# Stick-breaking attention sums moved to split f32r matmuls with overlaid score buffers, and the RMS-norm square sums for two norms gathered on the Pool engine

A Trainium2 kernel in raw Bass, reviewed for correctness before it was run.

## The reference

~~~python
import jax, jax.numpy as jnp
from jax import lax
import numpy as np
D_MODEL = 1024
BATCH = 1
SEQ = 512
DEPTH = 2
ATT_HEAD_DIM = 64
ATT_DIM = D_MODEL // 2
ATT_HEADS = ATT_DIM // ATT_HEAD_DIM
Q_BLOCK = 128
CONV_DIM = D_MODEL // 2
CONV_WIDTH = 3
POOL_WINDOWS = (2, 4, 8, 16)
N_POOL_GROUPS = len(POOL_WINDOWS)
POOL_DIM = D_MODEL // 2
POOL_GROUP_DIM = POOL_DIM // N_POOL_GROUPS
N_BRANCHES = 3
BRANCH_DIM = D_MODEL // 2
IN_COLS = 3 * ATT_DIM + 3 * CONV_DIM + POOL_DIM + N_BRANCHES * D_MODEL
PEER_HEADS = 8
N_KEYS = 128
N_EXPERTS = N_KEYS * N_KEYS
PEER_QUERY_DIM = 256
PEER_HALF_DIM = PEER_QUERY_DIM // 2
PEER_TOPK = 16
PEER_TOKEN_CHUNK = 128
PLE_DIM = 256
RMS_EPS = 1e-6
kernel_name = "hybrid_stickbreak_conv_pool_peer"
def rmsnorm(x, g):
    xf = x.astype(jnp.float32)
    y = xf * lax.rsqrt(jnp.mean(xf * xf, axis=-1, keepdims=True) + RMS_EPS)
    return (y * g.astype(jnp.float32)).astype(x.dtype)
def stick_breaking_attention(q, k, v):
    b, h, s, dh = q.shape
    nb = s // Q_BLOCK
    scale = dh ** -0.5
    q_blocks = q.reshape(b, h, nb, Q_BLOCK, dh).transpose(2, 0, 1, 3, 4)
    k_pos = jnp.arange(s)
    def block(args):
        blk, q_blk = args
        q_pos = blk * Q_BLOCK + jnp.arange(Q_BLOCK)
        mask = k_pos[None, :] < q_pos[:, None]
        z = jnp.einsum('bhqd,bhkd->bhqk', q_blk, k).astype(jnp.float32) * scale
        log_beta = jax.nn.log_sigmoid(z)
        log_stay = jnp.where(mask, jax.nn.log_sigmoid(-z), 0.0)
        log_remain = lax.cumsum(log_stay, axis=3, reverse=True) - log_stay
        w = jnp.where(mask, jnp.exp(log_beta + log_remain), 0.0)
        return jnp.einsum('bhqk,bhkd->bhqd', w.astype(v.dtype), v)
    out = lax.map(block, (jnp.arange(nb), q_blocks))
    return out.transpose(1, 2, 0, 3, 4).reshape(b, h, s, dh)
def causal_short_conv(u, w):
    s = u.shape[1]
    up = jnp.pad(u, ((0, 0), (CONV_WIDTH - 1, 0), (0, 0)))
    return sum(w[j] * up[:, j:j + s] for j in range(CONV_WIDTH))
def causal_pool_mixer(u, pool_w):
    s = u.shape[1]
    pos = jnp.arange(s)
    outs = []
    for gi, win in enumerate(POOL_WINDOWS):
        ug = u[..., gi * POOL_GROUP_DIM:(gi + 1) * POOL_GROUP_DIM].astype(jnp.float32)
        cs = jnp.cumsum(ug, axis=1)
        shifted = jnp.pad(cs, ((0, 0), (win, 0), (0, 0)))[:, :s]
        count = jnp.minimum(pos + 1, win).astype(jnp.float32)
        pooled = (cs - shifted) / count[None, :, None] - ug
        outs.append(jnp.einsum('bsc,cd->bsd', pooled.astype(u.dtype), pool_w[gi]))
    return jnp.concatenate(outs, axis=-1)
def peer_ffn(xn, w_query, sub_keys, expert_u, expert_v):
    b, s, d = xn.shape
    q = jnp.einsum('bsd,dn->bsn', xn, w_query).reshape(b, s, PEER_HEADS, 2, PEER_HALF_DIM)
    scores = jnp.einsum('bshpc,hpkc->bshpk', q, sub_keys).astype(jnp.float32)
    half_vals, half_idx = lax.top_k(scores, PEER_TOPK)
    cand_vals = (half_vals[..., 0, :, None] + half_vals[..., 1, None, :]).reshape(
        b, s, PEER_HEADS, PEER_TOPK * PEER_TOPK)
    cand_idx = (half_idx[..., 0, :, None] * N_KEYS + half_idx[..., 1, None, :]).reshape(
        b, s, PEER_HEADS, PEER_TOPK * PEER_TOPK)
    top_vals, top_pos = lax.top_k(cand_vals, PEER_TOPK)
    expert_idx = jnp.take_along_axis(cand_idx, top_pos, axis=-1)
    gates = jax.nn.softmax(top_vals, axis=-1)
    n_chunks = (b * s) // PEER_TOKEN_CHUNK
    n_sel = PEER_HEADS * PEER_TOPK
    xc = xn.reshape(n_chunks, PEER_TOKEN_CHUNK, d)
    ic = expert_idx.reshape(n_chunks, PEER_TOKEN_CHUNK, n_sel)
    gc = gates.reshape(n_chunks, PEER_TOKEN_CHUNK, n_sel).astype(xn.dtype)
    def chunk(args):
        x_t, i_t, g_t = args
        u = jnp.take(expert_u, i_t, axis=0)
        act = jax.nn.gelu(jnp.einsum('ted,td->te', u, x_t)) * g_t
        return jnp.einsum('te,ted->td', act, jnp.take(expert_v, i_t, axis=0))
    return lax.map(chunk, (xc, ic, gc)).reshape(b, s, d)
def setup_inputs(seed: int = 0) -> dict:
    key = jax.random.key(seed)
    ks = jax.random.split(key, 20)
    def nrm(k, shape, scale):
        return jax.random.normal(k, shape, jnp.float32) * scale
    return {
        "x": nrm(ks[0], (BATCH, SEQ, D_MODEL), 1.0),
        "p": nrm(ks[1], (DEPTH, BATCH, SEQ, PLE_DIM), 1.0),
        "norm_mix": 1.0 + nrm(ks[2], (DEPTH, D_MODEL), 0.02),
        "w_in": nrm(ks[3], (DEPTH, D_MODEL, IN_COLS), D_MODEL ** -0.5),
        "q_norm": 1.0 + nrm(ks[4], (DEPTH, ATT_HEAD_DIM), 0.02),
        "k_norm": 1.0 + nrm(ks[5], (DEPTH, ATT_HEAD_DIM), 0.02),
        "conv_w": nrm(ks[6], (DEPTH, CONV_WIDTH, CONV_DIM), CONV_WIDTH ** -0.5),
        "pool_w": nrm(ks[7], (DEPTH, N_POOL_GROUPS, POOL_GROUP_DIM, POOL_GROUP_DIM), POOL_GROUP_DIM ** -0.5),
        "pool_scale": 1.0 + nrm(ks[8], (DEPTH, POOL_DIM), 0.02),
        "w_branch": nrm(ks[9], (DEPTH, N_BRANCHES, BRANCH_DIM, D_MODEL), BRANCH_DIM ** -0.5),
        "w_out": nrm(ks[10], (DEPTH, D_MODEL, D_MODEL), D_MODEL ** -0.5),
        "norm_ffn": 1.0 + nrm(ks[11], (DEPTH, D_MODEL), 0.02),
        "w_query": nrm(ks[12], (DEPTH, D_MODEL, PEER_HEADS * PEER_QUERY_DIM), D_MODEL ** -0.5),
        "sub_keys": nrm(ks[13], (DEPTH, PEER_HEADS, 2, N_KEYS, PEER_HALF_DIM), PEER_HALF_DIM ** -0.5),
        "expert_u": nrm(ks[14], (DEPTH, N_EXPERTS, D_MODEL), D_MODEL ** -0.5),
        "expert_v": nrm(ks[15], (DEPTH, N_EXPERTS, D_MODEL), PEER_HEADS ** -0.5),
        "norm_ple": 1.0 + nrm(ks[16], (DEPTH, D_MODEL), 0.02),
        "w_ple_gate": nrm(ks[17], (DEPTH, D_MODEL, D_MODEL), D_MODEL ** -0.5),
        "w_ple_proj": nrm(ks[18], (DEPTH, PLE_DIM, D_MODEL), PLE_DIM ** -0.5),
    }
def reference(x, p, norm_mix, w_in, q_norm, k_norm, conv_w, pool_w, pool_scale, w_branch,
              w_out, norm_ffn, w_query, sub_keys, expert_u, expert_v, norm_ple,
              w_ple_gate, w_ple_proj):
    b, s, _ = x.shape
    splits = np.cumsum([ATT_DIM, ATT_DIM, ATT_DIM, CONV_DIM, CONV_DIM, CONV_DIM, POOL_DIM])
    h = x
    for i in range(DEPTH):
        xn = rmsnorm(h, norm_mix[i])
        proj = jnp.einsum('bsd,dn->bsn', xn, w_in[i])
        q, k, v, cb, cc, cu, pu, gate_logits = jnp.split(proj, splits, axis=-1)
        def heads(t):
            return t.reshape(b, s, ATT_HEADS, ATT_HEAD_DIM).transpose(0, 2, 1, 3)
        qh = rmsnorm(heads(q), q_norm[i])
        kh = rmsnorm(heads(k), k_norm[i])
        att = stick_breaking_attention(qh, kh, heads(v))
        att = att.transpose(0, 2, 1, 3).reshape(b, s, ATT_DIM)
        conv = cb * causal_short_conv(cc * cu, conv_w[i])
        pool = causal_pool_mixer(pu, pool_w[i]) * pool_scale[i]
        branches = jnp.stack([att, conv, pool], axis=2)
        branch_d = jnp.einsum('bsjc,jcd->bsjd', branches, w_branch[i])
        gates = jax.nn.sigmoid(gate_logits.reshape(b, s, N_BRANCHES, D_MODEL))
        mixed = jnp.sum(gates * branch_d, axis=2)
        h = h + jnp.einsum('bsd,de->bse', mixed, w_out[i])
        h = h + peer_ffn(rmsnorm(h, norm_ffn[i]), w_query[i], sub_keys[i], expert_u[i], expert_v[i])
        ple_gate = jax.nn.sigmoid(jnp.einsum('bsd,de->bse', rmsnorm(h, norm_ple[i]), w_ple_gate[i]))
        h = h + ple_gate * jnp.einsum('bsr,rd->bsd', p[i], w_ple_proj[i])
    return h
_drawn_inputs = setup_inputs
def setup_inputs(seed=0):
    import zlib
    import numpy as np
    out = dict(_drawn_inputs(seed))
    spreads = {}
    factors = {'q_norm': 4.365, 'k_norm': 4.07, 'pool_scale': 2.696, 'norm_ple': 32.829}
    for name, (base, spread) in spreads.items():
        noise = np.random.default_rng([zlib.crc32(name.encode()), seed]).standard_normal(out[name].shape)
        drawn = base * np.exp(spread * noise) if base else spread * noise
        out[name] = __import__('jax').numpy.asarray(drawn.astype(out[name].dtype))
    for name, factor in factors.items():
        out[name] = (out[name] * factor).astype(out[name].dtype)
    return out
~~~

## The kernel before

This version passed the check below.

Parts that the change does not touch are left out, as marked.

~~~python
import concourse.bass as bass
from concourse import mybir
from contextlib import ExitStack, contextmanager
P = 128
D, SEQ, DEPTH = 1024, 512, 2
DC = D // P
DH, SCALE_ROOT = 64, 8.0
NBLK = SEQ // P
PAIRS = 4
GROUPS = 4
NB = 3
HP, NK, TOPK = 16, 128, 16
PH = HP // 2
SLOTS = PH * TOPK
EPS = 1e-6
RING, RAW, AHEAD = 8, 4, 4
EG = 4
NG = NK // EG
MT = 3
M = MT * P
N_MIX = 0
N_GATE = N_MIX + 8 * PAIRS
N_BR = N_GATE + NB * DC
N_OUT = N_BR + NB * DC // 2
N_QRY = N_OUT + DC
N_U = N_QRY + HP
N_V = N_U + NK
N_PT = N_V + NK
N_PLE = N_PT + 4
T = N_PLE + DC
assert T % RING == 0 and N_U % RING == 4 and N_V % RING == 4
EARLY = 15
LAST_E = 2 * (EARLY - 1)
X_ODD = N_U + EARLY * EG
X_END = X_ODD + 12 * (EARLY - 1)
assert X_END + 7 * EG == N_PT and NG == 2 * EARLY + 2
TURNS = ((12, 8), (12, 19), (8, 29))
HOT_E, POOL_E, LOOP_E, LAST_T = 32, 76, 68, 116
V_MIX = 0
V_BR = V_MIX + 8 * PAIRS
V_OUT = V_BR + NB * DC
V_QRY = V_OUT + DC
V_PA = V_QRY + HP
V_ADD = V_PA + DC // 2
V_PB = V_ADD + DC
V_ALL = V_PB + DC // 2
A_U = NB * DC
A_PLE = A_U + NK
A_ALL = A_PLE + DC
assert V_ALL % 4 == 0
C_GAIN = 0
C_QG = C_GAIN + DEPTH * 3 * DC
C_KG = C_QG + DEPTH
C_CW = C_KG + DEPTH
C_PS = C_CW + DEPTH * GROUPS * 3
C_WIN = C_PS + DEPTH * GROUPS
C_CNT = C_WIN + GROUPS
C_EPS = C_CNT + GROUPS * 16
C_QEPS = C_EPS + 1
NVEC = C_QEPS + 1
TB = 32
NTB = M // TB
QUADS = M // 4
assert TB // 4 == DC and HOT_E + 2 * NTB == 56
DVE_LAYER, DVE_PAIR, DVE_TURN = 197, 11, 2
LOWEST = -3.0e38
class Steps:
    def __init__(self, eng, sem, passed):
        self.eng, self.sem, self.base, self.k, self.passed = eng, sem, 0, 0, passed
    def link(self, ins, apart=False):
        self.k += 1
        ins.then_inc(self.sem, 1)
# ... lines 73 to 83 left out
def trunk_kernel(nc, xT, stream, keys, vec, out):
    f32, f32r, u32 = mybir.dt.float32, mybir.dt.float32r, mybir.dt.uint32
    ALU, ACT, AX = mybir.AluOpType, mybir.ActivationFunctionType, mybir.AxisListType
    gate_table = nc.dram_tensor("gate_table", (NTB, P, NK * TB), f32, kind="Internal").ap()
    early = nc.dram_tensor("early", (P, NK, SEQ), f32, kind="Internal").ap()
# ... lines 89 to 96 left out
    KB = 1024
    o_h, o_c, o_raw, o_ring, o_x = area(16 * KB), area(4 * KB), area(16 * KB), area(64 * KB), area(32 * KB)
    o_r, o_t, o_b = area(32 * KB), area(19 * KB), area(24 * KB)
    assert top[0] <= 229368, top[0]
    hT = sb("hT", o_h, [P, DC, SEQ])
    ident = sb("ident", o_c, [P, P])
    ones = sb("ones", o_c + 512, [P, P])
    headones = sb("headones", o_c + 1024, [P, P])
    negtri = sb("negtri", o_c + 1536, [P, P])
    negones = sb("negones", o_c + 2048, [P, P])
    iota = sb("iota", o_c + 2560, [P, NK])
    vt = sb("vt", o_c + 3072, [P, NVEC])
    tailcol = sb("tailcol", o_c + 3712, [P, 1])
    tile0 = sb("tile0", o_c + 3744, [P, 1])
    raw = [sb(f"raw{i}", o_raw + 4 * KB * i, [P, 1024]) for i in range(RAW)]
    hi = [sb(f"hi{i}", o_ring + 8 * KB * i, [P, 1024], f32r) for i in range(RING)]
    lo = [sb(f"lo{i}", o_ring + 8 * KB * i + 4 * KB, [P, 1024], f32r) for i in range(RING)]
    xh = sb("xh", o_x, [P, DC, SEQ], f32r)
    xl = sb("xl", o_x + 16 * KB, [P, DC, SEQ], f32r)
    brh = sb("brh", o_x, [P, 2, GROUPS, SEQ], f32r)
    brl = sb("brl", o_x + 16 * KB, [P, 2, GROUPS, SEQ], f32r)
    sq = sb("sq", o_t + 39 * KB, [P, 2, SEQ])
    xt = sb("xt", o_t + 4 * KB, [P, 2, SEQ])
    rs = sb("rs", o_t + 8 * KB, [P, SEQ])
    attE = sb("attE", o_r, [P, NBLK, SEQ])
    attS = sb("attS", o_r + 8 * KB, [P, NBLK, SEQ])
    attW = sb("attW", o_r + 16 * KB, [P, NBLK, SEQ])
    qb = sb("qb", o_r + 24 * KB, [P, SEQ])
    kb = sb("kb", o_r + 26 * KB, [P, SEQ])
    vb = sb("vb", o_r + 28 * KB, [P, NBLK, P])
    vT = sb("vT", o_r + 30 * KB, [P, SEQ])
    qrs = sb("qrs", o_t, [P, SEQ])
    ksq = sb("ksq", o_t + 2 * KB, [P, SEQ])
    ccb = sb("ccb", o_t + 4 * KB, [P, SEQ])
    uc = sb("uc", o_t + 6 * KB, [P, 2 + SEQ])
    pw = sb("pw", o_t + 8256, [P, 5, 16 + SEQ])
    pfirst = sb("pfirst", o_t + 8256 + 10560, [P, 16])
    pv = sb("pv", o_t, [P, SEQ])
    ph = sb("ph", o_r + 30 * KB, [P, SEQ], f32r)
    pl = sb("pl", o_t + 2 * KB, [P, SEQ], f32r)
    BR = sb("BR", o_b, [P, NB, GROUPS, SEQ])
    G3 = sb("G3", o_r, [P, NB, DC, SEQ])
# ... lines 139 to 145 left out
    SC = sb("SC", o_t, [P, NBLK, HP, NK])
# ... lines 147 to 163 left out
    LB = sb("LB", o_r + 24 * KB, [P, 2, 4, NK])
    RB = sb("RB", o_r + 28 * KB, [P, 2, 4, NK])
# ... lines 166 to 185 left out
    with ctx:
        bank = [ctx.enter_context(nc.psum_tensor(f"bank{i}", [P, SEQ], f32)) for i in range(8)]
        def sem(name):
            return ctx.enter_context(nc.semaphore(name))
# ... lines 190 to 200 left out
        act_evac = sem("act_evac")
        const_ready = sem("const_ready")
        passed = sem("passed")
        sq_ready, sq_used, root_ready = sem("sq_ready"), sem("sq_used"), sem("root_ready")
        xt_ready, xh_ready, xl_ready = sem("xt_ready"), sem("xh_ready"), sem("xl_ready")
        ple_added = sem("ple_added")
        qk_sq, qk_ssq, qk_root = sem("qk_sq"), sem("qk_ssq"), sem("qk_root")
        v_turned, v_ready = sem("v_turned"), sem("v_ready")
        z_ready, abs_ready, ln_ready, sp_ready = sem("z_ready"), sem("abs_ready"), sem("ln_ready"), sem("sp_ready")
        sp_masked, arg_ready, w_ready, w_masked = sem("sp_masked"), sem("arg_ready"), sem("w_ready"), sem("w_masked")
        pv_ready, pv_taken = sem("pv_ready"), sem("pv_taken")
        pooled, pooled_hi, pooled_lo = sem("pooled"), sem("pooled_hi"), sem("pooled_lo")
        br_hi, br_lo, mix_ready, mix_hi, mix_lo = sem("br_hi"), sem("br_lo"), sem("mix_ready"), sem("mix_hi"), sem("mix_lo")
        keys_hi, keys_lo, qh_ready, scores_out, sc_ready = sem("keys_hi"), sem("keys_lo"), sem("qh_ready"), sem("scores_out"), sem("sc_ready")
        top_ready, ex_ready, slots_ready, turned, tabs_ready = sem("top_ready"), sem("ex_ready"), sem("slots_ready"), sem("turned"), sem("tabs_ready")
        hot_ready = sem("hot_ready")
        hot_used = sem("hot_used")
        staged = sem("staged")
        table_out = [sem("table_out0"), sem("table_out1")]
        gate_in = [sem("gate_in0"), sem("gate_in1")]
# ... lines 221 to 257 left out
        def _(pool):
# ... lines 259 to 268 left out
            steps.link(pool.affine_select(out=ident[:, :], in_=ones[:, :], compare_op=ALU.is_equal, fill=0.0,
                                          base=0, pattern=[[-1, P]], channel_multiplier=1))
            pool.affine_select(out=negtri[:, :], in_=negones[:, :], compare_op=ALU.is_ge, fill=0.0,
                               base=0, pattern=[[-1, P]], channel_multiplier=1).then_inc(const_ready, 1)
            def keep_later(buf, sb_, done):
                d = buf[:, sb_, sb_ * P:(sb_ + 1) * P]
                pool.affine_select(out=d, in_=d, compare_op=ALU.is_gt, fill=0.0,
                                   base=0, pattern=[[1, P]], channel_multiplier=-1).then_inc(done, 1)
            with pool.Fori(0, DEPTH) as l:
                with pool.Fori(0, 2 * PAIRS) as h:
                    a = l * (8 * PAIRS) + h * 4
                    for i, s in enumerate(reversed(range(NBLK))):
                        pool.wait_ge(sp_ready, a + i + 1)
                        apart(pool)
                        keep_later(attS, s, sp_masked)
                    for i, s in enumerate(reversed(range(NBLK))):
                        pool.wait_ge(w_ready, a + i + 1)
                        apart(pool)
                        keep_later(attW, s, w_masked)
                def split(k, i=0):
                    n = l * T + i * 8 + k
                    pool.wait_ge(hi_split, n + 1)
                    pool.tensor_tensor(lo[k % RING][:, :], raw[k % RAW][:, :], hi[k % RING][:, :].bitcast(f32),
                                       ALU.subtract).then_inc(lo_split, 1)
                pool.wait_ge(lo_split, RAW + l * T + N_U + AHEAD)
                apart(pool)
                with pool.Fori(0, (POOL_E - AHEAD) // 8) as c:
                    for k in range(8):
                        split(N_U + AHEAD + k, c)
                def cells(q):
                    apart(pool)
                    pool.indirect_dma_start(hval[:, q:q + 1], None, early_cells,
                                            bass.IndirectOffsetOnAxis(tail_h[:, q:q + 1], 0)).then_inc(h_in[q // 4 % 2], 16)
                def rows(j):
                    if j >= 4:
                        pool.wait_ge(axpy_done, l * SLOTS + (j - 2))
                    apart(pool)
                    pool.indirect_dma_start(vrow[j % 4][:, :], None, stream_rows,
                                            bass.IndirectOffsetOnAxis(tail_v[:, j:j + 1], 0)).then_inc(vrow_in[j % 4], 16)
                pool.wait_ge(tail_ready, l + 1)
                pool.wait_ge(tile_done, RING + l * T + N_V)
                for u in range(2):
                    pool.wait_ge(early_out[u], 16 + (l + 1) * (NK * 8))
                for q in range(4):
                    cells(q)
                for j in range(SLOTS):
                    rows(j)
                    if j + 4 < SLOTS:
                        cells(j + 4)
        @block.scalar
        def _(act):
            for z in range(2):
                act.dma_start(hT[:, z * DC // 2:(z + 1) * DC // 2, :], xT[:, z * DC // 2:(z + 1) * DC // 2, :]).then_inc(x_in[z], 16)
            act.dma_start(vt[:, :], vec).then_inc(vec_in, 16)
            act.sem_inc(act_evac, 2)
            act.sem_inc(staged, 2)
            for u in range(2):
                act.sem_inc(table_out[u], 16)
                act.sem_inc(early_out[u], 16)
            def split(l, k, i=0):
# ... lines 329 to 331 left out
                act.wait_ge(tile_done, n + 1)
                act.activation(hi[k % RING][:, 0:w], raw[k % RAW][:, 0:w], ACT.Copy).then_inc(hi_split, 1)
            def square(l, k, c):
                if k == 0:
# ... lines 336 to 338 left out
                else:
                    act.wait_ge(dve_evac, 4 + l * V_ALL + V_ADD + c + 1)
                act.wait_ge(sq_used, (l * 3 + k) * DC + c + 1)
                act.activation(sq[:, c % 2, :], hT[:, c, :], ACT.Square).then_inc(sq_ready, 1)
            def norm(l, k):
                o = l * 3 + k
                act.wait_ge(sq_used, 2 + o * DC + DC)
                act.activation(rs[:, :], bank[6][:, :], ACT.Sqrt, scale=1.0 / D, bias=vt[:, C_EPS:C_EPS + 1])\
                   .then_inc(root_ready, 1)
                for c in range(DC):
                    act.wait_ge(xt_ready, o * DC + c + 1)
                    act.activation(xh[:, c, :], xt[:, c % 2, :], ACT.Copy).then_inc(xh_ready, 1)
            for z in range(2):
                act.wait_ge(x_in[z], 16)
                for c in range(z * DC // 2, (z + 1) * DC // 2):
                    square(0, 0, c)
                    if z == 0:
                        split(0, c)
            act.wait_ge(vec_in, 16)
            with act.Fori(0, DEPTH) as l:
                norm(l, 0)
                with act.Fori(0, PAIRS) as b:
                    n0 = l * T + b * 8 + RING
                    s2 = l * (2 * PAIRS) + b * 2
                    act.wait_ge(tile_done, n0 + 1)
                    act.activation(ksq[:, :], bank[0][:, :], ACT.Square).then_inc(qk_sq, 1)
                    split(l, 4, b)
                    act.wait_ge(qk_ssq, s2 + 1)
                    act.activation(qrs[:, :], bank[2][:, :], ACT.Sqrt, bias=vt[:, C_QEPS:C_QEPS + 1])\
                       .then_inc(qk_root, 1)
                    act.wait_ge(tile_done, n0 + 2)
                    act.activation(ksq[:, :], bank[1][:, :], ACT.Square).then_inc(qk_sq, 1)
                    split(l, 5, b)
                    act.wait_ge(qk_ssq, s2 + 2)
                    act.activation(ksq[:, :], bank[3][:, :], ACT.Sqrt, scale=1.0 / DH, bias=vt[:, C_EPS:C_EPS + 1])\
                       .then_inc(qk_root, 1)
                    split(l, 6, b)
                    for h in range(2):
                        a = (s2 + h) * 4
                        for i, s in enumerate(reversed(range(NBLK))):
                            act.wait_ge(abs_ready, a + i + 1)
                            act.activation(attE[:, s, s * P:SEQ], attE[:, s, s * P:SEQ], ACT.Exp, scale=-1.0)\
                               .then_inc(exp_ready, 1)
                        for i, s in enumerate(reversed(range(NBLK))):
                            act.wait_ge(exp_ready, a + i + 1)
                            act.activation(attE[:, s, s * P:SEQ], attE[:, s, s * P:SEQ], ACT.Ln, bias=1.0)\
                               .then_inc(ln_ready, 1)
                        split(l, 7 if h == 0 else 9, b)
                        if h:
                            act.wait_ge(pooled, l * PAIRS + b + 1)
                            act.activation(ph[:, :], pv[:, :], ACT.Copy).then_inc(pooled_hi, 1)
                        for i, s in enumerate(reversed(range(NBLK))):
                            act.wait_ge(arg_ready, a + i + 1)
                            act.activation(attW[:, s, s * P:SEQ], bank[4 + s][:, s * P:SEQ], ACT.Exp)\
                               .then_inc(w_ready, 1)
                        split(l, 8 if h == 0 else 10, b)
                    split(l, 11, b)
                act.wait_ge(dve_evac, 4 + l * V_ALL + V_BR)
# ... lines 397 to 403 left out
                for j in range(NB):
# ... lines 405 to 408 left out
                    for c in range(GROUPS):
                        act.activation(brh[:, j % 2, c, :], BR[:, j, c, :], ACT.Copy).then_inc(br_hi, 1)
                    if j > 0:
                        for k in range(DC // 2):
                            split(l, N_BR + (j - 1) * (DC // 2) + k + AHEAD)
                for m in range(DC):
                    if m % 2 == 0:
                        split(l, N_BR + DC + m // 2 + AHEAD)
                    act.wait_ge(mix_ready, l * DC + m + 1)
                    act.activation(mh[:, m, :], G3[:, 0, m, :], ACT.Copy).then_inc(mix_hi, 1)
                for m in range(DC):
                    split(l, N_OUT + m + AHEAD)
# ... lines 421 to 425 left out
                act.wait_ge(keys_in, l * 16 + 16)
                act.activation(keyh[:, :, :], keyraw[:, :, :], ACT.Copy).then_inc(keys_hi, 1)
                def take_scores(l, i, k):
                    act.wait_ge(scores_out, l * HP + i * 8 + k + 1)
# ... lines 430 to 432 left out
                with act.Fori(0, HP // 8) as i:
                    for k in range(8):
                        act.wait_ge(tile_done, RING + l * T + N_QRY + i * 8 + k + 1)
                        act.activation(qh[:, k % 2, :], bank[k % 2][:, :], ACT.Copy).then_inc(qh_ready, 1)
                        split(l, N_QRY + k + AHEAD, i)
                        if k:
# ... lines 439 to 455 left out
                def exponents(c):
                    act.wait_ge(top_ready, l * NBLK + c + 1)
                    act.activation(ex[:, :, :], ex[:, :, :], ACT.Exp).then_inc(ex_ready, 1)
                for e in range(HOT_E):
# ... lines 460 to 492 left out
                def high(g, u):
                    act.wait_ge(a_ready, l * NG + g + 1)
                    act.activation(ah[:, u, :, :], af[:, :, :], ACT.Copy).then_inc(ah_ready, 1)
                for e in range(LAST_T, NK):
                    dense_gelu(N_U + e, e)
# ... lines 498 to 507 left out
                apart(act)
                def period(i, z, prep=True, ahead=True):
                    k0 = N_V + z * EG + AHEAD
                    split(l, k0, i)
# ... lines 512 to 543 left out
        def _(dve):
# ... lines 545 to 551 left out
            def split(l, k, i=0):
# ... lines 553 to 555 left out
                dve.tensor_tensor(lo[k % RING][:, 0:w], raw[k % RAW][:, 0:w],
                                  hi[k % RING][:, 0:w].bitcast(f32), ALU.subtract).then_inc(lo_split, 1)
            def inverse(l, k):
                dve.wait_ge(root_ready, l * 3 + k + 1)
# ... lines 560 to 578 left out
            for z in range(2):
                dve.wait_ge(x_in[z], 16)
            dve.wait_ge(const_ready, 1)
            for k in range(AHEAD):
                split(0, k)
            link(dve.memset(tile0[:, :], float(X_ODD + EG)))
            with steps.loop(DEPTH, DVE_LAYER) as l:
# ... lines 586 to 589 left out
                with steps.loop(PAIRS, DVE_PAIR) as b:
# ... lines 591 to 603 left out
                    link(dve.reciprocal(ksq[:, :], ksq[:, :]))
                    dve.scalar_tensor_tensor(kb[:, :], bank[1][:, :], vt[:, bass.ds(l + C_KG, 1)], ksq[:, :],
                                             ALU.mult, ALU.mult).then_inc(dve_evac, 1)
                    def softplus(h, meanwhile):
                        a = s1 * 8 + h * 4
                        for i, s in enumerate(reversed(range(NBLK))):
                            dve.wait_ge(z_ready, a + i + 1)
                            dve.tensor_scalar(attE[:, s, s * P:SEQ].bitcast(u32), bank[4 + s][:, s * P:SEQ].bitcast(u32),
                                              0x7FFFFFFF, None, ALU.bitwise_and).then_inc(abs_ready, 1)
                        meanwhile()
                        for i, s in enumerate(reversed(range(NBLK))):
                            dve.wait_ge(ln_ready, a + i + 1)
                            dve.scalar_tensor_tensor(attS[:, s, s * P:SEQ], bank[4 + s][:, s * P:SEQ], 0.0,
                                                     attE[:, s, s * P:SEQ], ALU.max, ALU.add).then_inc(sp_ready, 1)
                    def turn_v():
                        dve.wait_ge(v_turned, s1 + 1)
                        dve.tensor_copy(vb[:, :, :].rearrange("p s c -> p (s c)"), bank[2][:, :]).then_inc(v_ready, 1)
                        split(l, 6, b)
                    def pool_tokens():
                        taken(4)
                        for w in range(GROUPS):
                            link(dve.tensor_tensor(pw[:, w + 1, 16:], pw[:, w, 16:], pw[:, w, 16 - (1 << w):16 + SEQ - (1 << w)],
                                                   ALU.add))
                        total = pw[:, bass.ds(b + 1, 1), :].rearrange("p a t -> p (a t)")
                        link(dve.scalar_tensor_tensor(pv[:, :], total[:, 16:], vt[:, bass.ds(b + C_WIN, 1)], pw[:, 0, 16:],
                                                      ALU.mult, ALU.subtract))
                        link(dve.tensor_tensor(pfirst[:, :], total[:, 16:32], vt[:, bass.ds(b * 16 + C_CNT, 16)], ALU.mult))
                        dve.tensor_tensor(pv[:, 0:16], pfirst[:, :], pw[:, 0, 16:32], ALU.subtract).then_inc(pooled, 1)
                    softplus(0, turn_v)
                    dve.wait_ge(tile_done, n0 + 4)
                    dve.tensor_copy(pw[:, 0, 16:], bank[0][:, :]).then_inc(dve_evac, 1)
                    split(l, 7, b)
                    dve.wait_ge(tile_done, n0 + 5)
                    dve.tensor_copy(ccb[:, :], bank[1][:, :]).then_inc(dve_evac, 1)
                    split(l, 8, b)
                    softplus(1, pool_tokens)
                    split(l, 9, b)
                    dve.wait_ge(pooled_hi, s1 + 1)
                    dve.tensor_tensor(pl[:, :], pv[:, :], ph[:, :].bitcast(f32), ALU.subtract).then_inc(pooled_lo, 1)
                    taken(5)
                    dve.wait_ge(tile_done, n0 + 6)
                    dve.tensor_tensor(uc[:, 2:2 + SEQ], bank[0][:, :], ccb[:, :], ALU.mult).then_inc(dve_evac, 1)
                    taken(6)
                    y = BR[:, 1, bass.ds(b, 1), :].rearrange("p a t -> p (a t)")
                    def tap(j):
                        return vt[:, bass.ds(l * (GROUPS * 3) + b * 3 + (C_CW + j), 1)]
                    link(dve.tensor_scalar(y, uc[:, 0:SEQ], tap(0), None, ALU.mult))
                    for j in (1, 2):
                        link(dve.scalar_tensor_tensor(y, uc[:, j:j + SEQ], tap(j), y, ALU.mult, ALU.add))
                    split(l, 10, b)
                    dve.wait_ge(tile_done, n0 + 7)
# ... lines 655 to 659 left out
                    dve.tensor_scalar(BR[:, 2, bass.ds(b, 1), :].rearrange("p a t -> p (a t)"), bank[2][:, :],
                                      vt[:, bass.ds(l * GROUPS + b + C_PS, 1)], None, ALU.mult).then_inc(dve_evac, 1)
                    split(l, 11, b)
                with dve.Fori(0, NB) as j:
# ... lines 664 to 671 left out
                def mixed_low(m):
                    dve.wait_ge(mix_hi, l * DC + m + 1)
                    dve.tensor_tensor(ml[:, m, :], G3[:, 0, m, :], mh[:, m, :].bitcast(f32), ALU.subtract).then_inc(mix_lo, 1)
                branch_low(0)
                for j in range(NB):
                    for m in range(DC):
# ... lines 678 to 689 left out
                        if j:
# ... lines 691 to 694 left out
                            else:
                                add.then_inc(mix_ready, 1)
                                if m:
                                    mixed_low(m - 1)
                mixed_low(DC - 1)
                for m in range(DC):
                    dve.wait_ge(tile_done, RING + l * T + N_OUT + m + 1)
                    dve.tensor_tensor(hT[:, m, :], hT[:, m, :], bank[m % 2][:, :], ALU.add).then_inc(dve_evac, 1)
                    split(l, N_OUT + m + AHEAD)
                inverse(l, 1)
                norm(l, 1)
                dve.wait_ge(keys_hi, l + 1)
                dve.tensor_tensor(keyl[:, :, :], keyraw[:, :, :], keyh[:, :, :].bitcast(f32), ALU.subtract).then_inc(keys_lo, 1)
                with dve.Fori(0, HP // 8) as i:
                    for k in range(8):
# ... lines 710 to 717 left out
                def select(c):
# ... lines 719 to 748 left out
                    for z, eq in ((0, eqi), (1, eqj)):
# ... lines 750 to 753 left out
                        link(dve.tensor_reduce(slot3[:, z, :, :], eq[:, :, :, :], AX.X, ALU.add))
                    dve.wait_ge(ex_ready, l * NBLK + c + 1)
                    link(dve.tensor_reduce(ssum[:, 0, :], ex[:, :, :], AX.X, ALU.add))
                    link(dve.reciprocal(ssum[:, 1, :], ssum[:, 0, :]))
# ... lines 758 to 806 left out
                def low(g, u):
                    dve.wait_ge(ah_ready, l * NG + g + 1)
                    dve.tensor_tensor(al[:, u, :, :], af[:, :, :], ah[:, u, :, :].bitcast(f32), ALU.subtract)\
                       .then_inc(al_ready, 1)
                def period(i, z, prep=True):
                    k0 = N_V + z * EG + AHEAD
                    if prep:
# ... lines 814 to 818 left out
                    for r in range(4):
                        dve.wait_ge(vrow_in[r], l * (SLOTS * 4) + i * 32 + (z * 16 + 16))
                        dve.wait_ge(axpy_done, l * SLOTS + i * 8 + (z * 4 + r + 1))
                        dve.scalar_tensor_tensor(acc[:, :], vrow[r][:, :], aval[:, z, r:r + 1], acc[:, :],
                                                 ALU.mult, ALU.add).then_inc(axpy_done, 1)
                        split(l, k0 + r, i)
                        if prep and r == 1:
# ... lines 826 to 845 left out
                def project(m):
                    if m < DC - 1:
                        dve.wait_ge(v_out, l * (DC - 1) + m + 1)
                    else:
                        dve.wait_ge(tile_done, RING + l * T + N_PLE)
                    dve.tensor_copy(pj[:, m, :], bank[(6 if m < DC // 2 else 4) + m % 2][:, :]).then_inc(dve_evac, 1)
                for m in range(DC // 2):
                    project(m)
                    split(l, N_PT + m + AHEAD)
                for c in range(DC):
                    dve.wait_ge(turned_back, l * DC + c + 1)
                    dve.tensor_tensor(hT[:, c, :], hT[:, c, :], bank[c % 4][:, :], ALU.add).then_inc(dve_evac, 1)
                project(DC // 2)
                inverse(l, 2)
# ... lines 860 to 862 left out
                for m in range(DC):
                    dve.wait_ge(act_evac, 2 + l * A_ALL + A_PLE + m + 1)
                    link(dve.tensor_tensor(pj[:, m, :], pj[:, m, :], ge[:, m % 2, :], ALU.mult))
                    dve.tensor_tensor(hT[:, m, :], hT[:, m, :], pj[:, m, :], ALU.add).then_inc(ple_added, 1)
                    split(l, N_PLE + m + AHEAD)
        @block.tensor
        def _(pe):
            pe.sem_inc(tile_done, RING)
            pe.sem_inc(sq_used, 2)
            pe.sem_inc(hot_used, 2)
            pe.wait_ge(const_ready, 1)
            def three(out_ap, w, mov_h, mov_l, first, last):
                slot, a = w
                for i, (st, mv) in enumerate(((hi, mov_h), (hi, mov_l), (lo, mov_h))):
                    ins = pe.matmul(out_ap, st[slot][:, a:a + P], mv, start=first and i == 0, stop=last and i == 2)
                return ins
            def dense(l, k, out_ap, mov, i=0, after=None, half=None):
                if half != 1:
                    pe.wait_ge(lo_split, RAW + l * T + i * 8 + k + 1)
                for c in range(DC) if half is None else range(half * DC // 2, (half + 1) * DC // 2):
                    if after is not None:
                        pe.wait_ge(after[0], after[1] + c + 1)
                    ins = three(out_ap, (k % RING, c * P), mov[0][:, c, :], mov[1][:, c, :], c == 0, c == DC - 1)
                if half != 0:
                    ins.then_inc(tile_done, 1)
            def norm_sum(l, k, c):
                pe.wait_ge(sq_ready, (l * 3 + k) * DC + c + 1)
                pe.matmul(bank[6][:, :], ones[:, :], sq[:, c % 2, :], start=c == 0, stop=c == DC - 1,
                          skip_group_check=True).then_inc(sq_used, 1)
            for c in range(DC):
                norm_sum(0, 0, c)
            with pe.Fori(0, DEPTH) as l:
                with pe.Fori(0, PAIRS) as b:
                    s1 = l * PAIRS + b
                    v0 = l * V_ALL + b * 8
                    def taken(n):
                        pe.wait_ge(dve_evac, v0 + 4 + n)
                    def mix(k, to, half=None):
                        dense(l, k, bank[to][:, :], (xh, xl), b, (xl_ready, l * 3 * DC) if k == 0 else None, half)
                    def ssq(z):
                        pe.wait_ge(qk_sq, s1 * 2 + z + 1)
                        pe.matmul(bank[2 + z][:, :], headones[:, :], ksq[:, :], start=True, stop=True).then_inc(qk_ssq, 1)
                    def scores(h):
                        r = h * DH
                        for s in reversed(range(NBLK)):
                            pe.matmul(bank[4 + s][:, s * P:SEQ], kb[r:r + DH, s * P:(s + 1) * P], qb[r:r + DH, s * P:SEQ],
                                      start=True, stop=True, skip_group_check=True).then_inc(z_ready, 1)
                    def remain(h):
                        a = s1 * 8 + h * 4
                        for i, s in enumerate(reversed(range(NBLK))):
                            pe.wait_ge(sp_masked, a + i + 1)
                            for j in range(s, NBLK):
                                ins = pe.matmul(bank[4 + s][:, j * P:SEQ], (negtri if j == s else negones)[:, :],
                                                attS[:, j, j * P:SEQ], start=False, stop=True, skip_group_check=True)
                            ins.then_inc(arg_ready, 1)
                    def weigh(h):
                        r = h * DH
                        pe.wait_ge(w_masked, s1 * 8 + h * 4 + 4)
                        for s in range(NBLK):
                            ins = pe.matmul(bank[3][r:r + DH, s * P:SEQ], vb[:, s, r:r + DH], attW[:, s, s * P:SEQ],
                                            start=s == 0, stop=s == NBLK - 1, skip_group_check=True)
                        return ins
                    taken(-1)
# ... lines 926 to 953 left out
                    pe.wait_ge(lo_split, RAW + l * T + b * 8 + 8)
                    three(bank[2][:, :], (7, 0), ph[:, :], pl[:, :], True, True).then_inc(tile_done, 1)
                    weigh(1).then_inc(pv_ready, 1)
                with pe.Fori(0, NB) as j:
# ... lines 958 to 960 left out
                for j in range(NB):
                    for m in range(DC):
# ... lines 963 to 966 left out
                        for c in range(GROUPS):
                            if m == 0:
                                pe.wait_ge(br_lo, (l * NB + j) * GROUPS + c + 1)
                            ins = three(bank[m % 2][:, :], (k % RING, (m % 2 * GROUPS + c) * P), brh[:, j % 2, c, :],
                                        brl[:, j % 2, c, :], c == 0, c == GROUPS - 1)
                        ins.then_inc(tile_done if m % 2 else half_out, 1)
                for m in range(DC):
                    pe.wait_ge(dve_evac, 4 + l * V_ALL + V_OUT + m - 1)
                    dense(l, N_OUT + m, bank[m % 2][:, :], (mh, ml), after=(mix_lo, l * DC) if m == 0 else None)
                    if m:
                        norm_sum(l, 1, m - 1)
                norm_sum(l, 1, DC - 1)
                def key_scores(i, k):
                    n = i * 8 + k
                    pe.wait_ge(dve_evac, 4 + l * V_ALL + V_QRY + n + 1)
                    if k >= 2:
                        pe.wait_ge(sc_ready, l * HP + n - 1)
                    pe.wait_ge(keys_lo, l + 1)
                    for c in range(NBLK):
                        o = bank[2 + k % 2][:, c * P:(c + 1) * P]
                        kh, kl = (t[:, bass.ds(n, 1), :].rearrange("p a k -> p (a k)") for t in (keyh, keyl))
                        a, b_ = (t[:, k % 2, c * P:(c + 1) * P] for t in (qh, ql))
                        pe.matmul(o, a, kh, start=True, stop=False)
                        pe.matmul(o, a, kl, start=False, stop=False)
                        ins = pe.matmul(o, b_, kh, start=False, stop=True)
                    ins.then_inc(scores_out, 1)
                with pe.Fori(0, HP // 8) as i:
# ... lines 994 to 1035 left out
                experts(LAST_T, NK - LAST_T)
                def values(i, z, first=False, last=False):
                    pe.wait_ge(al_ready, l * NG + i * 2 + z + 1)
                    for k in range(EG):
# ... lines 1040 to 1075 left out
                for c in range(DC):
                    if c >= 4:
                        pe.wait_ge(dve_evac, 4 + l * V_ALL + V_ADD + c - 3)
                    for m in range(MT + 1):
                        rows = vout[:, m, c * P:(c + 1) * P] if m < MT else acc[:, c * P:(c + 1) * P]
                        ins = pe.transpose(bank[c % 4][:, m * P:(m + 1) * P], rows, ident[:, :])
                    ins.then_inc(turned_back, 1)
                    if c >= 2:
                        norm_sum(l, 2, c - 2)
                norm_sum(l, 2, DC - 2)
                project(DC // 2)
                norm_sum(l, 2, DC - 1)
                for m in range(DC // 2 + 1, DC):
                    project(m)
                for m in range(DC):
                    pe.wait_ge(act_evac, l * A_ALL + A_PLE + m + 1)
                    dense(l, N_PLE + m, bank[4 + m % 2][:, :], (xh, xl), after=(xl_ready, (l * 3 + 2) * DC) if m == 0 else None)
                    if m:
                        norm_sum(l + 1, 0, m - 1)
                norm_sum(l + 1, 0, DC - 1)
def _tiles(w):
    k, n = w.shape
    return w.reshape(k // P, P, n // P, P).transpose(2, 1, 0, 3).reshape(n // P, P, -1)
def _stream(a, i):
    import numpy as np
    win = _tiles(a["w_in"][i])
    q, k, v, cb, cc, cu, pu = (win[4 * j:4 * j + 4] for j in range(7))
    pmap = np.zeros((GROUPS, P, 1024), win.dtype)
    pmap[:, :, 0:P] = a["pool_w"][i]
# ... lines 1105 to 1118 left out
def kernel(**inputs):
# ... lines 1120 to 1141 left out
    aps = [nc.dram_tensor(f"in_{k}", v.shape, mybir.dt.from_np(v.dtype), kind="ExternalInput").ap() for k, v in ins.items()]
    out = nc.dram_tensor("out_0", (P, DC, SEQ), mybir.dt.float32, kind="ExternalOutput").ap()
# ... lines 1144 to 1148 left out
~~~

## The change

The change takes load off TensorE. The suffix sums of the stick-breaking attention run as two f32r matmuls per block, on a rounded high part and its remainder, in place of one fp32 matmul, with the constant matrices re-rounded to f32r at start-up. Buffers are overlaid to make room: the weights take the space of `attE`, and the remainder takes the space of `attS`. For two of the three norms Pool adds most of the squared chunks into `sqs`, so PE needs two matmuls per norm, and a table-set preload and an earlier `pool_tokens()` tidy the ACT and DVE schedules.

~~~diff
--- before.py
+++ after.py
@@ -103,8 +103,10 @@
     ones = sb("ones", o_c + 512, [P, P])
     headones = sb("headones", o_c + 1024, [P, P])
     negtri = sb("negtri", o_c + 1536, [P, P])
     negones = sb("negones", o_c + 2048, [P, P])
+    tri_r = sb("tri_r", o_c + 1536, [P, P], f32r)
+    ones_r = sb("ones_r", o_c + 2048, [P, P], f32r)
     iota = sb("iota", o_c + 2560, [P, NK])
     vt = sb("vt", o_c + 3072, [P, NVEC])
     tailcol = sb("tailcol", o_c + 3712, [P, 1])
     tile0 = sb("tile0", o_c + 3744, [P, 1])
@@ -115,13 +117,16 @@
     xl = sb("xl", o_x + 16 * KB, [P, DC, SEQ], f32r)
     brh = sb("brh", o_x, [P, 2, GROUPS, SEQ], f32r)
     brl = sb("brl", o_x + 16 * KB, [P, 2, GROUPS, SEQ], f32r)
     sq = sb("sq", o_t + 39 * KB, [P, 2, SEQ])
+    sqs = sb("sqs", o_t + 36 * KB, [P, SEQ])
     xt = sb("xt", o_t + 4 * KB, [P, 2, SEQ])
     rs = sb("rs", o_t + 8 * KB, [P, SEQ])
     attE = sb("attE", o_r, [P, NBLK, SEQ])
     attS = sb("attS", o_r + 8 * KB, [P, NBLK, SEQ])
-    attW = sb("attW", o_r + 16 * KB, [P, NBLK, SEQ])
+    attW = sb("attW", o_r, [P, NBLK, SEQ])
+    attSh = sb("attSh", o_r + 16 * KB, [P, NBLK, SEQ], f32r)
+    attSl = sb("attSl", o_r + 8 * KB, [P, NBLK, SEQ], f32r)
     qb = sb("qb", o_r + 24 * KB, [P, SEQ])
     kb = sb("kb", o_r + 26 * KB, [P, SEQ])
     vb = sb("vb", o_r + 28 * KB, [P, NBLK, P])
     vT = sb("vT", o_r + 30 * KB, [P, SEQ])
@@ -207,8 +212,9 @@
         qk_sq, qk_ssq, qk_root = sem("qk_sq"), sem("qk_ssq"), sem("qk_root")
         v_turned, v_ready = sem("v_turned"), sem("v_ready")
         z_ready, abs_ready, ln_ready, sp_ready = sem("z_ready"), sem("abs_ready"), sem("ln_ready"), sem("sp_ready")
         sp_masked, arg_ready, w_ready, w_masked = sem("sp_masked"), sem("arg_ready"), sem("w_ready"), sem("w_masked")
+        sp_hi, sp_lo, signs_ready = sem("sp_hi"), sem("sp_lo"), sem("signs_ready")
         pv_ready, pv_taken = sem("pv_ready"), sem("pv_taken")
         pooled, pooled_hi, pooled_lo = sem("pooled"), sem("pooled_hi"), sem("pooled_lo")
         br_hi, br_lo, mix_ready, mix_hi, mix_lo = sem("br_hi"), sem("br_lo"), sem("mix_ready"), sem("mix_hi"), sem("mix_lo")
         keys_hi, keys_lo, qh_ready, scores_out, sc_ready = sem("keys_hi"), sem("keys_lo"), sem("qh_ready"), sem("scores_out"), sem("sc_ready")
@@ -284,8 +290,16 @@
                     for i, s in enumerate(reversed(range(NBLK))):
                         pool.wait_ge(w_ready, a + i + 1)
                         apart(pool)
                         keep_later(attW, s, w_masked)
+                def gather_squares(o):
+                    pool.wait_ge(sq_ready, o * DC + 2)
+                    pool.tensor_tensor(sqs[:, :], sq[:, 0, :], sq[:, 1, :], ALU.add).then_inc(sq_used, 2)
+                    for c in range(2, DC - 1):
+                        pool.wait_ge(sq_ready, o * DC + c + 1)
+                        pool.wait_ge(sq_used, 2 + o * DC + c)
+                        pool.tensor_tensor(sqs[:, :], sqs[:, :], sq[:, c % 2, :], ALU.add).then_inc(sq_used, 1)
+                gather_squares(l * 3 + 1)
                 def split(k, i=0):
                     n = l * T + i * 8 + k
                     pool.wait_ge(hi_split, n + 1)
                     pool.tensor_tensor(lo[k % RING][:, :], raw[k % RAW][:, :], hi[k % RING][:, :].bitcast(f32),
@@ -314,8 +328,9 @@
                 for j in range(SLOTS):
                     rows(j)
                     if j + 4 < SLOTS:
                         cells(j + 4)
+                gather_squares(l * 3 + 3)
         @block.scalar
         def _(act):
             for z in range(2):
                 act.dma_start(hT[:, z * DC // 2:(z + 1) * DC // 2, :], xT[:, z * DC // 2:(z + 1) * DC // 2, :]).then_inc(x_in[z], 16)
@@ -353,8 +368,11 @@
                 for c in range(z * DC // 2, (z + 1) * DC // 2):
                     square(0, 0, c)
                     if z == 0:
                         split(0, c)
+            act.wait_ge(const_ready, 1)
+            act.activation(tri_r[:, :], negtri[:, :], ACT.Copy).then_inc(signs_ready, 1)
+            act.activation(ones_r[:, :], negones[:, :], ACT.Copy).then_inc(signs_ready, 1)
             act.wait_ge(vec_in, 16)
             with act.Fori(0, DEPTH) as l:
                 norm(l, 0)
                 with act.Fori(0, PAIRS) as b:
@@ -371,8 +389,9 @@
                     split(l, 5, b)
                     act.wait_ge(qk_ssq, s2 + 2)
                     act.activation(ksq[:, :], bank[3][:, :], ACT.Sqrt, scale=1.0 / DH, bias=vt[:, C_EPS:C_EPS + 1])\
                        .then_inc(qk_root, 1)
+                    act.preload_act_table_set("natural_log_exp_and_others")
                     split(l, 6, b)
                     for h in range(2):
                         a = (s2 + h) * 4
                         for i, s in enumerate(reversed(range(NBLK))):
@@ -382,8 +401,11 @@
                         for i, s in enumerate(reversed(range(NBLK))):
                             act.wait_ge(exp_ready, a + i + 1)
                             act.activation(attE[:, s, s * P:SEQ], attE[:, s, s * P:SEQ], ACT.Ln, bias=1.0)\
                                .then_inc(ln_ready, 1)
+                        for i, s in enumerate(reversed(range(NBLK))):
+                            act.wait_ge(sp_masked, a + i + 1)
+                            act.activation(attSh[:, s, s * P:SEQ], attS[:, s, s * P:SEQ], ACT.Copy).then_inc(sp_hi, 1)
                         split(l, 7 if h == 0 else 9, b)
                         if h:
                             act.wait_ge(pooled, l * PAIRS + b + 1)
                             act.activation(ph[:, :], pv[:, :], ACT.Copy).then_inc(pooled_hi, 1)
@@ -609,13 +631,18 @@
                         for i, s in enumerate(reversed(range(NBLK))):
                             dve.wait_ge(z_ready, a + i + 1)
                             dve.tensor_scalar(attE[:, s, s * P:SEQ].bitcast(u32), bank[4 + s][:, s * P:SEQ].bitcast(u32),
                                               0x7FFFFFFF, None, ALU.bitwise_and).then_inc(abs_ready, 1)
-                        meanwhile()
+                        if meanwhile is not None:
+                            meanwhile()
                         for i, s in enumerate(reversed(range(NBLK))):
                             dve.wait_ge(ln_ready, a + i + 1)
                             dve.scalar_tensor_tensor(attS[:, s, s * P:SEQ], bank[4 + s][:, s * P:SEQ], 0.0,
                                                      attE[:, s, s * P:SEQ], ALU.max, ALU.add).then_inc(sp_ready, 1)
+                        for i, s in enumerate(reversed(range(NBLK))):
+                            dve.wait_ge(sp_hi, a + i + 1)
+                            dve.tensor_tensor(attSl[:, s, s * P:SEQ], attS[:, s, s * P:SEQ],
+                                              attSh[:, s, s * P:SEQ].bitcast(f32), ALU.subtract).then_inc(sp_lo, 1)
                     def turn_v():
                         dve.wait_ge(v_turned, s1 + 1)
                         dve.tensor_copy(vb[:, :, :].rearrange("p s c -> p (s c)"), bank[2][:, :]).then_inc(v_ready, 1)
                         split(l, 6, b)
@@ -634,10 +661,11 @@
                     dve.tensor_copy(pw[:, 0, 16:], bank[0][:, :]).then_inc(dve_evac, 1)
                     split(l, 7, b)
                     dve.wait_ge(tile_done, n0 + 5)
                     dve.tensor_copy(ccb[:, :], bank[1][:, :]).then_inc(dve_evac, 1)
+                    pool_tokens()
                     split(l, 8, b)
-                    softplus(1, pool_tokens)
+                    softplus(1, None)
                     split(l, 9, b)
                     dve.wait_ge(pooled_hi, s1 + 1)
                     dve.tensor_tensor(pl[:, :], pv[:, :], ph[:, :].bitcast(f32), ALU.subtract).then_inc(pooled_lo, 1)
                     taken(5)
@@ -870,8 +898,9 @@
             pe.sem_inc(tile_done, RING)
             pe.sem_inc(sq_used, 2)
             pe.sem_inc(hot_used, 2)
             pe.wait_ge(const_ready, 1)
+            pe.wait_ge(signs_ready, 2)
             def three(out_ap, w, mov_h, mov_l, first, last):
                 slot, a = w
                 for i, (st, mv) in enumerate(((hi, mov_h), (hi, mov_l), (lo, mov_h))):
                     ins = pe.matmul(out_ap, st[slot][:, a:a + P], mv, start=first and i == 0, stop=last and i == 2)
@@ -887,8 +916,14 @@
                     ins.then_inc(tile_done, 1)
             def norm_sum(l, k, c):
                 pe.wait_ge(sq_ready, (l * 3 + k) * DC + c + 1)
                 pe.matmul(bank[6][:, :], ones[:, :], sq[:, c % 2, :], start=c == 0, stop=c == DC - 1,
+                          skip_group_check=True).then_inc(sq_used, 1)
+            def last_sums(o):
+                pe.wait_ge(sq_used, 2 + o * DC + DC - 1)
+                pe.matmul(bank[6][:, :], ones[:, :], sqs[:, :], start=True, stop=False, skip_group_check=True)
+                pe.wait_ge(sq_ready, o * DC + DC)
+                pe.matmul(bank[6][:, :], ones[:, :], sq[:, 1, :], start=False, stop=True,
                           skip_group_check=True).then_inc(sq_used, 1)
             for c in range(DC):
                 norm_sum(0, 0, c)
             with pe.Fori(0, DEPTH) as l:
@@ -909,12 +944,13 @@
                                       start=True, stop=True, skip_group_check=True).then_inc(z_ready, 1)
                     def remain(h):
                         a = s1 * 8 + h * 4
                         for i, s in enumerate(reversed(range(NBLK))):
-                            pe.wait_ge(sp_masked, a + i + 1)
+                            pe.wait_ge(sp_lo, a + i + 1)
                             for j in range(s, NBLK):
-                                ins = pe.matmul(bank[4 + s][:, j * P:SEQ], (negtri if j == s else negones)[:, :],
-                                                attS[:, j, j * P:SEQ], start=False, stop=True, skip_group_check=True)
+                                for part in (attSh, attSl):
+                                    ins = pe.matmul(bank[4 + s][:, j * P:SEQ], (tri_r if j == s else ones_r)[:, :],
+                                                    part[:, j, j * P:SEQ], start=False, stop=True, skip_group_check=True)
                             ins.then_inc(arg_ready, 1)
                     def weigh(h):
                         r = h * DH
                         pe.wait_ge(w_masked, s1 * 8 + h * 4 + 4)
@@ -972,11 +1008,9 @@
                         ins.then_inc(tile_done if m % 2 else half_out, 1)
                 for m in range(DC):
                     pe.wait_ge(dve_evac, 4 + l * V_ALL + V_OUT + m - 1)
                     dense(l, N_OUT + m, bank[m % 2][:, :], (mh, ml), after=(mix_lo, l * DC) if m == 0 else None)
-                    if m:
-                        norm_sum(l, 1, m - 1)
-                norm_sum(l, 1, DC - 1)
+                last_sums(l * 3 + 1)
                 def key_scores(i, k):
                     n = i * 8 + k
                     pe.wait_ge(dve_evac, 4 + l * V_ALL + V_QRY + n + 1)
                     if k >= 2:
@@ -1089,11 +1123,9 @@
                     project(m)
                 for m in range(DC):
                     pe.wait_ge(act_evac, l * A_ALL + A_PLE + m + 1)
                     dense(l, N_PLE + m, bank[4 + m % 2][:, :], (xh, xl), after=(xl_ready, (l * 3 + 2) * DC) if m == 0 else None)
-                    if m:
-                        norm_sum(l + 1, 0, m - 1)
-                norm_sum(l + 1, 0, DC - 1)
+                last_sums(l * 3 + 3)
 def _tiles(w):
     k, n = w.shape
     return w.reshape(k // P, P, n // P, P).transpose(2, 1, 0, 3).reshape(n // P, P, -1)
 def _stream(a, i):
~~~

## The check

The check is the build for the chip, then a run in the instruction-level simulator with its race detector on. The run must end, and the outputs must be finite and agree with the reference within bounds. The ways it can end:

A. it passes
B. a data race: two accesses to the same memory (SBUF, PSUM or DRAM) that nothing orders, a PSUM bank conflict among them
C. a semaphore race: a wait that different increments can meet, or an increment or clear that is not ordered with a wait and can change what the wait sees
D. deadlock or hang: instructions wait on each other for ever, whether the build finds the cycle, the simulator stops, or the run times out
E. NaN or inf turns up in an output or on the way
F. wrong values: finite, but they differ from the reference by more than the check allows
G. a read of memory that was never written or still holds another tile's data, or an access out of bounds
H. the build refuses the kernel: no space, an operand or instruction that the hardware rules do not allow, or a check of the builder such as low-precision accumulation
I. the chip stops the program with an error

## The review, before the run

**Start-up order of PE and ACT (least trusted).** PE now runs `pe.wait_ge(const_ready, 1)` and then `pe.wait_ge(signs_ready, 2)` before any matmul, so before `norm_sum(0, 0, c)`. The only increments of `signs_ready` are the two ACT copies into `tri_r` and `ones_r`. In ACT's program these stand after the loop that issues `square(0, 0, c)` for all eight chunks.

`square` waits with `act.wait_ge(sq_used, (l * 3 + k) * DC + c + 1)`. At l = 0, k = 0 that is 1, 2, 3, … 8. PE supplies 2 by `pe.sem_inc(sq_used, 2)`, so c = 0 and c = 1 pass.

c = 2 needs 3. The next increment must come from `norm_sum(0, 0, 0)`, which sits behind PE's `signs_ready` wait. Pool's increments cannot help: `gather_squares(l * 3 + 1)` waits for `sq_ready` of 10 and stands after the attention loops. `last_sums` comes later still on PE.

So ACT holds at `sq_used >= 3` with the value 2, and PE holds at `signs_ready >= 2` with the value 0. DVE stops in `split(0, 2)`, because ACT has issued only two `hi_split` increments. Pool stops at its first `sp_ready`. No DMA completion breaks this cycle.

Before the change PE waited only on `const_ready` from Pool, and the cycle did not exist. Part of the `k == 0` branch of `square` is hidden, but the `sq_used` wait is outside that branch. `norm` waits for `2 + o * DC + DC`, which confirms the starting credit of two.

**Steady-state `sq_used` counts.** Norm o starts at 8o+2. Pool adds 2, then five times 1, reaching 8o+9, which is what `last_sums` waits for. Its second matmul makes 8o+10. ACT's c = 7 needs 8o+8, reached when Pool has read c = 5 from the same half of `sq`. Safe.

**`sqs` placement.** It covers `o_t` + 36–38 KB, inside `BR[:, 2]`. For norm 1, Pool waits on `sq_ready`, which follows the branch reads. For the other norm, the places of `pj` and `ge` are not shown, so some doubt stays.

**`attS`, `attSh`, `attSl`.** The chain is `sp_ready` → Pool mask → `sp_masked` → ACT copy → `sp_hi` → DVE subtract in place → `sp_lo` → PE. PE's loop over `j >= s` reads only blocks already finished, in the order 3, 2, 1, 0. The next head's writes follow its `z_ready`, after `remain` on PE. Safe.

**`attW` over `attE`.** Within a head, DVE's last read of `attE` is ordered before ACT's write through `sp_lo` and `arg_ready`. Across heads, DVE's `abs` writes `attE` after `z_ready`, so `weigh(0)` must precede `scores(1)` on PE. Those lines are hidden. Across pairs, `weigh(1)` ends the pair, so that side is safe.

**Moved `pool_tokens`.** It now completes `pooled` before `softplus(1, None)`, while ACT's wait for `pooled` comes after its `sp_hi` copies. This closes no cycle among the visible lines.

**Constants.** `tri_r` and `ones_r` are rewritten in place after `const_ready`. The values 0 and -1 survive rounding, so the ACT copy is safe in value. The fault is only where it stands.

**Numerics and build.** The high part plus remainder keeps most of fp32, and f32r outputs from ACT and DVE are already used for `hi` and `lo`. The f32r matmuls into a bank started by an fp32 matmul, and the preload call, carry a small build risk.

Chances: A 2%, B 2%, C 1%, D 91%, E 0.5%, F 1%, G 0.5%, H 2%, I 0%.

Forecast: D.

## The result

The version deadlocked.

~~~text
DeadlockException: Deadlock detected!
simulate(): machine quiescent with 9 timeline(s) still parked — deadlock:
  core 0 I-13039: parked on SemWait { wait: SyncWait { sync_type: semaphore, id: 110, ant_name: Some("lo_split"), wait_mode: sem_ge_reg, wait_value: None, wait_reg: Some("SP_tmp_197") }, receive_overhead_ns: 0 }
  core 0 I-2265: parked on SemWait { wait: SyncWait { sync_type: semaphore, id: 129, ant_name: Some("sq_used"), wait_mode: sem_ge_imm, wait_value: Some(3), wait_reg: None }, receive_overhead_ns: 8 }
  core 0 I-2267: parked on DeviceAcquire { device: Engine { engine: Activation, component: WAIT_STAGE }, role: OTHER, parts: DeviceParts { mask: 65535, mode: 0 } }
  core 0 I-5164: parked on SemWait { wait: SyncWait { sync_type: semaphore, id: 109, ant_name: Some("hi_split"), wait_mode: sem_ge_imm, wait_value: Some(3), wait_reg: None }, receive_overhead_ns: 7 }
  core 0 I-5166: parked on DeviceAcquire { device: Engine { engine: DVE, component: WAIT_STAGE }, role: OTHER, parts: DeviceParts { mask: 65535, mode: 0 } }
  core 0 I-5167: parked on DeviceAcquire { device: Engine { engine: DVE, component: WAIT_STAGE }, role: OTHER, parts: DeviceParts { mask: 65535, mode: 0 } }
  core 0 I-5170: parked on DeviceAcquire { device: Engine { engine: DVE, component: WAIT_STAGE }, role: OTHER, parts: DeviceParts { mask: 65535, mode: 0 } }
  core 0 I-675: parked on SemWait { wait: SyncWait { sync_type: semaphore, id: 143, ant_name: Some("sp_ready"), wait_mode: sem_ge_reg, wait_value: None, wait_reg: Some("Pool_tmp_672") }, receive_overhead_ns: 8 }
  core 0 I-7939: parked on SemWait { wait: SyncWait { sync_type: semaphore, id: 150, ant_name: Some("signs_ready"), wait_mode: sem_ge_imm, wait_value: Some(2), wait_reg: None }, receive_overhead_ns: 12 }
  Core 0: ACT waits for PE, PE waits for ACT.
  The program has branches, so an instruction said to be still to come may never run.
  Core 0: ACT is stuck at I-2265 (Activation, kernel.py:357): sq_used (Sem129) is 2 and must be >= 3. PE I-7940 (Matmult, kernel.py:919) would add 1, but comes 1 instruction after I-7939, where PE is stuck; 29 more instructions would add to it.
  Core 0: PE is stuck at I-7939 (EventSemaphore, just before kernel.py:919): signs_ready (Sem150) is 0 and must be >= 2. ACT I-2289 (Activation, kernel.py:373) would add 1, but comes 15 instructions after I-2265, where ACT is stuck; 1 more instruction would add to it.
[cut]
~~~

## The repair

A later version passed the same check. Against the failing version:

~~~diff
--- before.py
+++ after.py
@@ -893,19 +893,18 @@
                     link(dve.tensor_tensor(pj[:, m, :], pj[:, m, :], ge[:, m % 2, :], ALU.mult))
                     dve.tensor_tensor(hT[:, m, :], hT[:, m, :], pj[:, m, :], ALU.add).then_inc(ple_added, 1)
                     split(l, N_PLE + m + AHEAD)
         @block.tensor
         def _(pe):
             pe.sem_inc(tile_done, RING)
             pe.sem_inc(sq_used, 2)
             pe.sem_inc(hot_used, 2)
             pe.wait_ge(const_ready, 1)
-            pe.wait_ge(signs_ready, 2)
             def three(out_ap, w, mov_h, mov_l, first, last):
                 slot, a = w
                 for i, (st, mv) in enumerate(((hi, mov_h), (hi, mov_l), (lo, mov_h))):
                     ins = pe.matmul(out_ap, st[slot][:, a:a + P], mv, start=first and i == 0, stop=last and i == 2)
                 return ins
             def dense(l, k, out_ap, mov, i=0, after=None, half=None):
                 if half != 1:
                     pe.wait_ge(lo_split, RAW + l * T + i * 8 + k + 1)
                 for c in range(DC) if half is None else range(half * DC // 2, (half + 1) * DC // 2):
@@ -920,18 +919,19 @@
                           skip_group_check=True).then_inc(sq_used, 1)
             def last_sums(o):
                 pe.wait_ge(sq_used, 2 + o * DC + DC - 1)
                 pe.matmul(bank[6][:, :], ones[:, :], sqs[:, :], start=True, stop=False, skip_group_check=True)
                 pe.wait_ge(sq_ready, o * DC + DC)
                 pe.matmul(bank[6][:, :], ones[:, :], sq[:, 1, :], start=False, stop=True,
                           skip_group_check=True).then_inc(sq_used, 1)
             for c in range(DC):
                 norm_sum(0, 0, c)
+            pe.wait_ge(signs_ready, 2)
             with pe.Fori(0, DEPTH) as l:
                 with pe.Fori(0, PAIRS) as b:
                     s1 = l * PAIRS + b
                     v0 = l * V_ALL + b * 8
                     def taken(n):
                         pe.wait_ge(dve_evac, v0 + 4 + n)
                     def mix(k, to, half=None):
                         dense(l, k, bank[to][:, :], (xh, xl), b, (xl_ready, l * 3 * DC) if k == 0 else None, half)
                     def ssq(z):
~~~

## Which parts matter

Each of these was run through the same check:

- only the part of the repair at lines 902 to 902 (from `pe.wait_ge(signs_ready, 2)`) of the failing version: passed the check
- only the part of the repair at lines 929 to 929 (from `with pe.Fori(0, DEPTH) as l:`) of the failing version: deadlocked, as before

## Why

**Code order on each engine.** PE's program starts with three credits, `pe.sem_inc(sq_used, 2)` among them, then `pe.wait_ge(const_ready, 1)`, then the new `pe.wait_ge(signs_ready, 2)`. Only after these does it issue the eight start-up calls `norm_sum(0, 0, c)`, each of which adds 1 to `sq_used`.

ACT's program has the opposite order. The loop that calls `square(0, 0, c)` for eight chunks comes first. After it stand the two copies that end in `.then_inc(signs_ready, 1)`.

**The arithmetic.** `square` contains `act.wait_ge(sq_used, (l * 3 + k) * DC + c + 1)`. With l = 0 and k = 0 this asks for 1, 2, 3 and so on. PE's credit of 2 lets c = 0 and c = 1 through. At c = 2 ACT needs 3.

The next increment belongs to the first `norm_sum`, which stands directly behind PE's new wait. That wait needs two increments from ACT copies that stand behind ACT's third square.

**The tool's message.** It reports the same two sides: "sq_used (Sem129) is 2 and must be >= 3" for ACT, and "signs_ready (Sem150) is 0 and must be >= 2" for PE. The PE matmul that would help "comes 1 instruction after I-7939, where PE is stuck". The ACT copy "comes 15 instructions after I-2265, where ACT is stuck".

The other parked entries fit as consequences. DVE waits for `hi_split` of 3, while ACT issues `split(0, c)` after each of the first four squares and had issued two. Pool waits at `sp_ready`, which needs the attention phase. An instruction with an SP register waits on `lo_split`; its source line is left out above, so its exact place is not counted here. The `DeviceAcquire` entries name the wait stages of ACT and DVE, where earlier instructions are held.

**The repair.** It deletes `pe.wait_ge(signs_ready, 2)` from the head of PE's program and puts the same wait after the `norm_sum(0, 0, c)` loop. The deletion is the cure. With it alone the check passes; with only the later wait added, the early one still stands and the run deadlocks as before.

This removes the cycle itself. PE can now run each start-up matmul as soon as `sq_ready` allows, so `sq_used` rises past 2. ACT finishes its squares and reaches the two copies.

**Is the later wait needed?** The check does not need it, since the deletion alone passed with the race detector on. The code offers a reason. The readers of `tri_r` and `ones_r` are the matmuls in `remain`, which wait on `sp_lo`. DVE raises `sp_lo` after `sp_hi`, and ACT raises `sp_hi` on copies that stand later in its program than the writes of `tri_r` and `ones_r`. So, as ACT runs its queue in order, the two constants are already ordered before their use. The later wait states that order explicitly and stays right if the chain changes.

**Not settled.** Since the repair touches only this wait, the rest of the change (the `attW` overlay, `gather_squares`, the split sums) also passes the check. Moving the two ACT copies ahead of the squares might break the cycle as well; not run.

## On a chip

The fault would hang a chip too: the two engines run separate instruction streams that meet only through semaphores, and each wait depends on an instruction behind the other engine's wait. This rests on the code and on the Trainium skill, "Debugging Trainium Hangs", which lists unsatisfiable semaphore waits as a cause of kernel hangs. No run on a chip is shown.

## The review in hindsight

The review was right, on the letter and on the mechanism. The deciding step was to treat a wait added at the head of PE's program as a wait in front of everything PE later supplies, and then to look for where ACT raises `signs_ready`. Counting did the rest: "c = 2 needs 3. The next increment must come from `norm_sum(0, 0, 0)`, which sits behind PE's `signs_ready` wait." The tool gives the same values, 2 against 3 and 0 against 2. The review also closed the escape routes by showing that Pool's new `sq_used` increments and `last_sums` come much later, and it foresaw the stops of DVE at the third `split` and of Pool at `sp_ready`.

One remark names only one end of the cycle: of the constants it wrote "the ACT copy is safe in value. The fault is only where it stands." The part runs show that the ACT copies could stay where they were. Taking out PE's early wait was enough for the check, and the order of the constants before their use was already carried by ACT's program order with `sp_hi` and `sp_lo`. The review did not trace that chain for `tri_r` and `ones_r`, so it did not note that the check can pass without the wait.

## What to carry to other kernels

When a wait is added at the head of an engine's program, list what that engine supplies after it and check whether the signalling engine needs any of that first. Write down the starting semaphore credits and count how far the other engine gets on them; here a credit of 2 let ACT issue two of eight squares. Consider placing a wait for a constant just before the phase that first reads it, repeat the same check for that place, and see whether an existing chain of semaphores already gives the order.
